# A change to a kernel

A Trainium2 kernel in raw Bass. Each change is traced through the code before it is run; then its result is given, and at the end why.

## The inputs

From the reference program:

~~~python
D_MODEL = 2048
BATCH = 1
SEQ = 512
DEPTH = 2
DEC_BATCH = 8
DEC_SEQ = 1
PAST_LEN = 512
PAGE_SIZE = 128
N_A = DEPTH // 2
N_B = DEPTH - N_A
D_POOL = D_MODEL
POOL_WINDOWS = (2, 4, 8, 16)
N_POOL_GROUPS = len(POOL_WINDOWS)
POOL_GROUP = D_POOL // N_POOL_GROUPS
POOL_BUF = max(POOL_WINDOWS) - 1
HEAD_DIM = 128
N_HEADS = D_MODEL // HEAD_DIM
N_KV = 4
GROUP_REP = N_HEADS // N_KV
D_ATT = N_HEADS * HEAD_DIM
D_KV = N_KV * HEAD_DIM
N_BRANCH = 3
CMP_LEN = 32
CMP_STRIDE = 16
SLC_BLOCK = 64
N_SEL = 8
WINDOW = 512
N_BUCKETS = 32
MAX_DISTANCE = 128
Q_BLOCK = 32
RMS_EPS = 1e-6
SCALE = HEAD_DIM ** -0.5
NEG_INF = -1e30
FORCE_SCORE = 1e9
kernel_name = 'yoco_pool_nsa_decode_step'
~~~

The reference program's inputs, by name, type and shape:

~~~text
x_prompt: float32 [1, 512, 2048]
x_sample: float32 [8, 1, 2048]
state_pool: float32 [1, 8, 15, 2048]
cache_k_cmp: float32 [40, 128, 4, 128]
cache_v_cmp: float32 [40, 128, 4, 128]
cache_k_slc: float32 [40, 128, 4, 128]
cache_v_slc: float32 [40, 128, 4, 128]
state_k_win: float32 [8, 512, 4, 128]
state_v_win: float32 [8, 512, 4, 128]
page_table: int32 [8, 4]
c_prompt: float32 [1, 2048]
c_sample: float32 [8, 2048]
g_norm: float32 [2, 2048]
w_ada: float32 [2, 2048, 6144]
b_ada: float32 [2, 6144]
w_in_a: float32 [1, 2048, 4096]
w_grp: float32 [1, 4, 512, 512]
pool_scale: float32 [1, 2048]
w_out_a: float32 [1, 2048, 2048]
g_kv: float32 [2048]
w_kv: float32 [2048, 3072]
pe_k: float32 [32, 128]
w_ck1: float32 [4096, 128]
w_ck2: float32 [128, 128]
pe_v: float32 [32, 128]
w_cv1: float32 [4096, 128]
w_cv2: float32 [128, 128]
rel_bias: float32 [32, 16]
w_in_b: float32 [1, 2048, 8240]
w_out_b: float32 [1, 2048, 2048]
g_final: float32 [2048]
~~~

## The kernel

This version passes the check below. Parts that the changes do not touch are left out, as marked.

~~~python
from contextlib import ExitStack
import numpy as np
import concourse.bass as bass
from concourse import mybir
F32 = mybir.dt.float32
F32R = mybir.dt.float32r
I32 = mybir.dt.int32
ALU = mybir.AluOpType
ACT = mybir.ActivationFunctionType
AX = mybir.AxisListType
P = 128
DM = 2048
KT = DM // P
TP, TS = 512, 8
T = TP + TS
HT = T // 2
NT = TP // P
ML = 48
NC = 9
NH, NKV, REP, HD = 16, 4, 4, 128
NBR = 3
PB = 15
WINDOWS = (2, 4, 8, 16)
NCMP = 31
CL, CS_ = 32, 16
NPG = 4
GLEN = 1025
# ... lines 28 to 30 left out
C_ID, C_ONE, C_RSUM, C_CNT, C_SELP, C_SEL19, C_OVL, C_IOTA, C_VIS, C_EPS, C_MSK, C_ROW, C_PER = 0, 128, 256, 384, 448, 480, 489, 498, 505, 506, 507, 571, 579
# ... lines 32 to 68 left out
def wait(eng, sem, value):
    if not (isinstance(value, int) and value <= 0):
        eng.wait_ge(sem, value)
class Own:
    def __init__(self, eng, sem):
        self.eng, self.sem, self.base, self.n = eng, sem, 0, 0
# ... lines 75 to 91 left out
def looped(eng, own, turns, body, head=1, tail=0):
    for i in range(head):
        own.turn(i, body)
    if turns > head + tail:
        with eng.Fori(head, turns - tail) as i:
            own.turn(i, body)
# ... lines 98 to 106 stand in the diff
    A = ins
    (y_prompt, y_sample, pool_p, k_cmp_p, v_cmp_p, k_slc_p, v_slc_p, k_win_p, v_win_p,
     pool_s, k_cmp_s, v_cmp_s, k_slc_s, v_slc_s, k_win_s, v_win_s) = outs
    with ExitStack() as ctx:
        def sem(name):
            return ctx.enter_context(nc.semaphore(name))
# ... lines 113 to 115 left out
        cursor = [BASE]
        def place(name, shape, dt=F32):
            n = int(np.prod(shape[1:])) * 4
            t = nc.alloc_sbuf_tensor_at(name, list(shape), dt, offset=cursor[0])
            cursor[0] += (n + 31) // 32 * 32
            return t
        RAW = [place(f"raw{i}", [P, 4, 256]) for i in range(4)]
        HI = [place(f"w_hi{i}", [P, 4, 256], F32R) for i in range(2)]
        LO = [place(f"w_lo{i}", [P, 4, 256], F32R) for i in range(2)]
# ... lines 125 to 131 stand in the diff
        HL = place("h_lo", [P, KT, T], F32R)
        h_end = y_at = cursor[0]
        Y = place("y", [P, KT, T])
        x_at = cursor[0]
        X = place("x", [P, KT, T])
        c_at = cursor[0]
        END = 229368
        cursor[0] = h_at
        CROW = place("c_rows", [NC, DM])
# ... lines 141 to 160 stand in the diff
        HF = [place(f"h_full{i}", [P, T]) for i in range(3)]
        RMS = nc.alloc_sbuf_tensor_at("rms", [P, T], F32, offset=cursor[0] - T * 4)
        c_norm_end = cursor[0]
# ... lines 164 to 180 stand in the diff
        RT = [place(f"resid_tmp{i}", [P, TS]) for i in range(2)]
        ZS = nc.alloc_sbuf_tensor_at("z_pool", [P, KT, T], F32, offset=x_at)
        cursor[0] = c_norm_end
        KS = place("k_slc_T", [P, NKV, T])
# ... lines 185 to 190 left out
        cursor[0] = y_at
# ... lines 192 to 196 left out
        cursor[0] = h_at
# ... lines 198 to 203 left out
        cursor[0] = c_at + TS * P * 4
# ... lines 205 to 210 left out
        cursor[0] = x_at
# ... lines 212 to 218 left out
        cursor[0] = c_at + TS * P * 4
# ... lines 220 to 224 left out
        cursor[0] = keep_end
        SZD = place("z_silu_sample", [P, NBR, NH, TS])
        QD = place("q_sample", [P, NH, TS])
        STAT = place("row_stats", [P, 16])
        GF = nc.alloc_sbuf_tensor_at("gates_T", [48, T], F32, offset=y_at)
        assert cursor[0] <= END, cursor[0]
        cursor[0] = h_at
        cursor[0] = h_at
# ... lines 233 to 240 left out
        SD = [place(f"scores_sample{i}", [P, 513]) for i in range(2)]
        SC = place("scores_cmp", [P, NCMP])
# ... lines 243 to 253 left out
        cursor[0] = x_at
# ... lines 255 to 259 left out
        cursor[0] = y_at
        cursor[0] = h_at
        YN = [place(f"y_rows{i}", [P, DM]) for i in range(5)]
        assert cursor[0] <= h_end
        def bank(name):
            return ctx.enter_context(nc.psum_tensor(name, [P, 512], F32))
        D = [bank(f"acc{i}") for i in range(4)]
        S = [bank(f"work{i}") for i in range(3)]
        O = bank("out_acc")
# ... lines 269 to 272 left out
        vc_scr = dram("vc_scr", (NCMP, NKV * P))
        gd_scr = dram("gd_scr", (NBR, P))
        bd_scr = dram("bd_scr", (P, 513))
# ... lines 276 to 282 stand in the diff
        first_done = sem("first_tile_done")
        acc_free = sem("acc_free")
        own = {e: sem(f"own_{e}") for e in ("act", "dve", "pool", "pe")}
        s_con = sem("consts_in")
        s_rows = sem("setup_rows_in")
        s_x = [sem(f"x_rows_in{i}") for i in range(2)]
        s_rel = sem("rel_in")
        s_negrow = sem("neg_row")
# ... lines 291 to 302 stand in the diff
        sq_ready = sem("square_ready")
        sq_used = sem("square_used")
        rms_ready = sem("rms_ready")
# ... lines 306 to 310 left out
        h_ready = sem("h_ready")
        s_sp = sem("state_rows_in")
        s_ut = sem("u_turned")
        s_ute = sem("u_rows_ready")
# ... lines 315 to 318 left out
        s_x0 = sem("x_first_out")
# ... lines 320 to 382 left out
        def dyn(t, i, n=1):
            return t[:, bass.ds(i, n)] if not isinstance(i, int) else t[:, i:i + n]
        def flat(ap):
            return ap.rearrange("p a n -> p (a n)")
        def cols(w, j, at, n=256):
            w = w.rearrange("(k p) n -> p k n", p=P)[:, 4 * j:4 * j + 4]
            return w[:, :, bass.ds(at, n)] if not isinstance(at, int) else w[:, :, at:at + n]
        w_a, w_oa, w_kv, w_b, w_ob = A["w_in_a"][0], A["w_out_a"][0], A["w_kv"], A["w_in_b"][0], A["w_out_b"][0]
# ... lines 391 to 394 left out
        def _(sp):
            o = Own(sp, own["pe"])
            def load(q, j, src, n=256):
                wait(sp, lo_ready, 4 * q + j - 3)
                sp.dma_start(RAW[j][:, :, 0:n], src).then_inc(raw_full[j], 16)
            def quads(q0, w, n, at=lambda i: i * 256, first=0):
                def body(i):
                    if not (isinstance(i, int) and i < first):
# ... lines 403 to 417 stand in the diff
            quads(Q_OA, w_oa, 8)
            quads(Q_KV, w_kv, 12)
            for j in range(4):
                load(Q_G, j, cols(w_b, j, 4 * DM, 48), 48)
            sp.wait_ge(w_used, 4 * Q_G)
            sp.wait_ge(s_pt, 16)
            def page_loads(i, b, free, value, cache):
                page = [sp.value_load(PTAB[0:1, bass.ds(b * NPG + t, 1)], min_val=0, max_val=cache.shape[0] - 1) for t in range(NPG)]
                wait(sp, free, value)
# ... lines 427 to 444 left out
            def state_load(i, b, state):
                src = state.rearrange("b (t p) g d -> b p t (g d)", p=P)
                src = src[bass.ds(b, 1)] if not isinstance(b, int) else src[b:b + 1]
# ... lines 448 to 473 left out
            for t in range(5):
# ... lines 475 to 478 left out
                sp.dma_start(dst, YN[t][0:rows, :]).then_inc(yn_out, 16)
            sp.wait_ge(yn_out, 80)
        @block.gpsimd
        def _(pool):
            o = Own(pool, own["pool"])
            pool.dma_start(CON[:, :], A["consts"]).then_inc(s_con, 16)
            pool.dma_start(CROW[0:1, :], A["c_prompt"]).then_inc(s_rows, 16)
            pool.dma_start(CROW[1:NC, :], A["c_sample"]).then_inc(s_rows, 16)
# ... lines 487 to 517 stand in the diff
                    pool.wait_ge(tn_ready, KT * a + k + 1)
                    wait(pool, h_ready, KT * a + k - 2)
                    tn, hf = TN[k % 2][:, TP:T], HF[k % 3][:, TP:T]
                    o(nc.gpsimd.tensor_tensor(hf, tn, AMOD[:, l, k, 1:NC], ALU.mult))
                    nc.gpsimd.tensor_tensor(hf, hf, MODT[:, ML * l + k, 1:NC], ALU.add).then_inc(hfs_ready, 1)
            pool.wait_ge(amod, 1)
            apply(0)
# ... lines 525 to 530 stand in the diff
                    pool.dma_start(b_scr[4 * n:4 * n + 4], bass.AP(tensor=g_scr.tensor, offset=4 * n * 2 * GLEN + P,
                                                                   ap=[[2 * GLEN, 4], [-1, P], [1, 512]])).then_inc(s_bscr, 16)
                else:
                    c, b = divmod(n - NH // 4, TS)
                    pool.dma_start((k_win_s, v_win_s)[c][b, 0:TP - 1], A[("state_k_win", "state_v_win")[c]][b, 1:TP]).then_inc(s_copy, 16)
            pool.wait_ge(s_ute, 4)
            pool.dma_start(pool_p[0, 0], UT[0:PB, :]).then_inc(s_uo, 16)
            pool.dma_start(pool_s[0][:, PB - 1, :], UT[PB:PB + TS, :]).then_inc(s_uo, 16)
            for i in range(2):
                o(nc.gpsimd.memset(PAD[i][:, 0:16], 0.0))
            for g, w in enumerate(WINDOWS):
                for k in range(4 * g, 4 * g + 4):
# ... lines 543 to 545 left out
                    src, step = 0, 2
                    while step < w:
                        o(nc.gpsimd.tensor_tensor(PAD[1 - src][:, 16:16 + TP], PAD[src][:, 16:16 + TP], PAD[src][:, 16 - step:16 + TP - step], ALU.add))
                        src, step = 1 - src, 2 * step
# ... lines 550 to 573 left out
            pool.wait_ge(h_ready, 2 * KT)
            for i, n in enumerate("kv"):
                pool.dma_start(W2[i][:, :], A[f"w_c{n}2"]).then_inc(s_cw, 16)
                pool.dma_start(PE_[i][:, :], A[f"pe_{n}"]).then_inc(s_cw, 16)
            for i in range(6):
# ... lines 579 to 584 stand in the diff
            pool.wait_ge(acc_free, 2 * (D_G + 1))
            for br in range(NBR):
# ... lines 587 to 596 left out
            def head_loads(i):
# ... lines 598 to 600 left out
                for br, v in enumerate((kv_out_p[3], kv_out_p[5])):
                    src = gd(v)
                    src = src[bass.ds(g, 1)] if not isinstance(g, int) else src[g:g + 1]
# ... lines 604 to 610 left out
                for u in range(6):
# ... lines 612 to 617 left out
                    else:
                        at = 0
# ... lines 620 to 648 left out
            for br in range(2):
                def probs(i, br=br):
                    for s in range(4):
# ... lines 652 to 656 left out
                        nc.gpsimd.tensor_tensor(cut(PPAD[s % 2]), cut(PTD[br]), mk, ALU.mult).then_inc(pp_ready, 1)
                looped(pool, o, 2, probs)
            pool.wait_ge(ydec, 1)
            pool.dma_start(flat(X[:, :, :]), x_scr).then_inc(s_xb, 16)
            pool.wait_ge(s_copy, 16 * (1 + 2 * TS))
            pool.wait_ge(s_uo, 32)
        @block.scalar
# ... lines 664 to 681 stand in the diff
                wait(act, sq_used, KT * r + k - 1)
                nc.scalar.activation((SQ if r else SQ0)[slot][:, :], dyn(X, k).rearrange("p o t -> p (o t)"), ACT.Square).then_inc(sq_ready, 1)
            def squares(r, i):
                for mm in range(2):
# ... lines 686 to 716 stand in the diff
                for k in range(KT + 1):
                    if k < KT:
                        act.wait_ge(tn_ready, KT * a + k + 1)
                        if a == 3:
                            nc.scalar.activation(X[:, k, :], TN[k % 2][:, :], ACT.Copy, scale=vec(3, k)).then_inc(hf_ready, 1)
# ... lines 722 to 724 left out
                        wait(act, h_ready, KT * a + k - 2)
# ... lines 726 to 744 left out
            def dense_tile(q, d, mm):
                if mm == 0:
                    act.wait_ge(first_done, d + 1)
                else:
                    act.wait_ge(w_used, 4 * q + 4)
# ... lines 750 to 753 left out
            def u_pairs(i):
                for q, j in ahead(Q_U + i):
                    hi(q, j)
# ... lines 757 to 763 stand in the diff
                    hi(q, j)
                for mm in range(2):
                    dense_tile(Q_Z + i, D_Z + i, mm)
# ... lines 767 to 773 stand in the diff
            def y_hi(n, k):
                nc.scalar.activation(HH[:, k, :], Y[:, k, :], ACT.Copy).then_inc(ys_hi, 1)
# ... lines 776 to 791 left out
            def resid_pairs(r, q0, skip):
                def body(i):
                    for q, j in ahead(q0 + i):
                        if not (skip and isinstance(i, int) and i == 7 and j == 0):
                            hi(q, j)
                        if j == 1 and not (isinstance(i, int) and i == 0):
                            squares(r, i - 1)
# ... lines 799 to 804 left out
            for i, dst in enumerate((KCF, VCF, KS, VF, KW, VF)):
                if i == 5:
                    act.wait_ge(kv_tr, 20)
                def kv_pair(pp, i=i, dst=dst):
# ... lines 809 to 811 left out
                    for mm in range(2):
                        dense_tile(q, d, mm)
                        for half in range(2):
                            to = dyn(dst, 2 * pp + mm)[:, :, half * HT:(half + 1) * HT].rearrange("p o t -> p (o t)")
# ... lines 816 to 823 left out
            def pages_out(n, slot, used=None):
# ... lines 825 to 828 left out
                for g in (1, 3):
                    act.wait_ge(ctr, 4 * n + g + 1)
                    nc.scalar.activation(RT_T[slot][:, g, :], S[1][:, :], ACT.Copy).then_inc(ctre[1], 1)
            pages_out(0, 0)
            act.wait_ge(s_pee, 4)
            def hiddens(b):
                for kv in range(2):
                    if not (isinstance(b, int) and 2 * b + kv == 15):
                        pages_out(2 * b + kv + 1, 1 - kv)
                    hidden(2 * b + kv, kv, not (isinstance(b, int) and b == 0))
            looped(act, o, TS, hiddens, 1, 1)
# ... lines 840 to 845 stand in the diff
            act.wait_ge(w_used, 4 * (Q_G + 1))
            for half in range(2):
                last = nc.scalar.activation(GF[:, half * HT:(half + 1) * HT], D[half][0:48, 0:HT], ACT.Sigmoid)
            last.then_inc(acc_free, 2)
            def exps(n, u):
# ... lines 851 to 853 left out
                else:
                    at = 0
                    for t in range(NT):
                        w = P * (t + 1)
                        last = nc.scalar.activation(PR[:, at:at + w], PR[:, at:at + w], ACT.Exp,
                                                    bias=STAT[:, t:t + 1], accum_out=STAT[:, 4 + t:5 + t])
                        at += w
                    last.then_inc(e_done, 1)
            def turned(n, u):
# ... lines 863 to 869 left out
            def heads(i):
                for s in range(17):
                    if s < 16:
                        hi(Q_H + 4 * i + (s + 1) // 4, (s + 1) % 4)
                    if s >= 3 and s % 4 in (3, 0):
                        mm, blk = (0, s // 4) if s % 4 == 3 else (1, s // 4 - 1)
                        dense_tile(Q_H + 4 * i + blk, D_H + 4 * i + blk, mm)
                        if blk == 0:
# ... lines 878 to 880 left out
                            to = dyn(QD, 2 * i + mm).rearrange("p o b -> p (o b)")
                            nc.scalar.activation(to, D[2 * mm + 1][:, TP - HT:HT], ACT.Copy, scale=SCALE).then_inc(acc_free, 1)
                        else:
# ... lines 884 to 886 left out
                            to = dyn(SZD[:, blk - 1], 2 * i + mm).rearrange("p o b -> p (o b)")
# ... lines 888 to 909 left out
            for n in range(3):
                act.wait_ge(sd_step, n + 1)
                src = (SC[:, :], SD[0][:, :], SD[1][:, :])[n]
# ... lines 913 to 921 left out
        def _(dve):
            o = Own(dve, own["dve"])
            V = nc.vector
            def lo(q, j):
                dve.wait_ge(hi_ready, 4 * q + j + 1)
# ... lines 927 to 937 stand in the diff
                    dve.wait_ge(s_t, 2 + 4 * t + k4 + 1)
                    V.tensor_copy(X[:, 4 * k4:4 * k4 + 4, t * P:t * P + n],
                                  S[k4 % 2][:, :].rearrange("p (k t) -> p k t", k=4)[:, :, 0:n]).then_inc(s_te, 1)
            for n in range(6):
                dve.wait_ge(s_t, 22 + n + 1)
# ... lines 943 to 981 stand in the diff
                        t = n % 5
                        rows = P if t < NT else TS
                        dve.wait_ge(yn_tr, n + 1)
                        V.tensor_copy(YN[t][0:rows, 512 * k4:512 * k4 + 512], S[0][0:rows, :]).then_inc(yn_ready[0], 1)
            def apply(a):
                for k in range(KT + 2):
                    if k < KT:
                        if a or k >= 2:
                            dve.wait_ge(hf_ready, KT * a + k - 1)
                            if a in (0, 2):
                                wait(dve, hfs_ready, KT * (a // 2) + k - 1)
                        V.tensor_tensor(TN[k % 2][:, :], X[:, k, :], RSTD[:, :], ALU.mult).then_inc(tn_ready, 1)
                    if a == 3 and k in (7, 11, 15, 17):
                        y_rows({7: 0, 11: 1, 15: 2, 17: 3}[k])
                    if k >= 2 and a < 3:
                        dve.wait_ge(hhi_ready, KT * a + k - 1)
                        V.tensor_tensor(HL[:, k - 2, :], HF[(k - 2) % 3][:, :], HH[:, k - 2, :].bitcast(F32), ALU.subtract).then_inc(h_ready, 1)
            apply(0)
            def los(q0, n):
                def body(i):
# ... lines 1002 to 1008 stand in the diff
            dve.wait_ge(s_ps, 1)
            for g, w in enumerate(WINDOWS):
                us = Y[:, 4 * g:4 * g + 4, TP:T]
                ps = O[:, 32 * g:32 * g + 32].rearrange("p (k b) -> p k b", k=4)
                o(V.tensor_tensor(STMP[:, :, :], ps, us, ALU.add))
                last = V.scalar_tensor_tensor(out=us, in0=STMP[:, :, :], scalar=1.0 / w, in1=us, op0=ALU.mult, op1=ALU.subtract)
# ... lines 1015 to 1021 stand in the diff
            def y_lo(n, k):
                dve.wait_ge(ys_hi, KT * n + k + 1)
                V.tensor_tensor(HL[:, k, :], Y[:, k, :], HH[:, k, :].bitcast(F32), ALU.subtract).then_inc(ys, 1)
            pooled_lo(0)
            pooled_lo(1)
            for n in range(8):
# ... lines 1028 to 1033 stand in the diff
                    else:
                        dve.wait_ge(w_used, 4 * Q_MIX + n + 1)
                    m = 2 * n + mm
# ... lines 1037 to 1045 left out
            def resid(l, q0, d0):
                def body(i):
                    for q, j in ahead(q0 + i):
                        if not (l == 1 and isinstance(i, int) and i == 7 and j == 0):
                            lo(q, j)
                    for mm in range(2):
                        m = 2 * i + mm
                        if mm == 0:
                            dve.wait_ge(first_done, d0 + i + 1)
                        else:
                            dve.wait_ge(w_used, 4 * (q0 + i) + 4)
                        x = dyn(X, m).rearrange("p o t -> p (o t)")
                        gate = dyn(MODT, m + ML * l + 2 * KT).rearrange("p o n -> p (o n)")
                        a, b = D[2 * mm], D[2 * mm + 1]
                        V.scalar_tensor_tensor(out=x[:, 0:HT], in0=a[:, 0:HT], scalar=gate[:, 0:1], in1=x[:, 0:HT], op0=ALU.mult, op1=ALU.add)
                        V.scalar_tensor_tensor(out=x[:, HT:TP], in0=b[:, 0:TP - HT], scalar=gate[:, 0:1], in1=x[:, HT:TP], op0=ALU.mult, op1=ALU.add)
                        dve.wait_ge(acc_free, 2 * (d0 + i) + mm - 1)
                        o(V.tensor_tensor(RT[mm][:, :], b[:, TP - HT:HT], gate[:, 1:NC], ALU.mult))
# ... lines 1064 to 1069 stand in the diff
            for i, src in enumerate((KCF, VCF, KS, VF, KW, VF)):
                los(Q_KV + 2 * i, 2)
                for t in range(5):
# ... lines 1073 to 1127 left out
            W_AT = [0, 1, 3, 6]
            def softmax(i, u):
# ... lines 1130 to 1139 left out
                else:
                    where = (S[1][:, 384:512], S[2][:, 0:256], S[1][:, 0:384], S[0][:, :])
                    V.memset(STAT[:, 12:13], 0.0)
                    for t in range(NT):
                        w = P * (t + 1)
                        at = W_AT[t] * P
# ... lines 1146 to 1149 left out
            def factor(i, u):
# ... lines 1151 to 1155 left out
                at = 2 * i + (br * NH + hh)
# ... lines 1157 to 1162 left out
            def turned(i, u):
# ... lines 1164 to 1267 left out
            apply(3)
        @block.tensor
        def _(pe):
# ... lines 1271 to 1282 stand in the diff
                for k4 in range(4):
                    pe.wait_ge(s_te, 4 * t + k4 + 1)
                    for k in range(4):
# ... lines 1286 to 1291 stand in the diff
                pe.wait_ge(s_te, 21 + n)
                at = (n // 3) * GLEN + (n % 3) * 512
# ... lines 1294 to 1336 stand in the diff
                    for half in range(2):
                        last = mm_(out[half][0:n, 0:HT], part[slot][:, kk, cols_], src[:, k, half * HT:(half + 1) * HT],
                                   start=(first and part is HI and src is hi_src), stop=(end and part is LO))
                return last
            def quad(q, d, j, ready=None):
                pe.wait_ge(lo_ready, 4 * q + j + 1)
                if ready is not None:
                    pe.wait_ge(ready[0], ready[1] + 4 * (j + 1))
                for mm in range(2):
                    if j == 0:
                        wait(pe, acc_free, 2 * d + mm - 1)
                    for kk in range(4):
                        last = products(D[2 * mm:2 * mm + 2], j % 2, kk, mm, HH, HL, 4 * j + kk, j == 0 and kk == 0, j == 3 and kk == 3)
                    if mm == 0 and j == 3:
                        last.then_inc(first_done, 1)
                last.then_inc(w_used, 1)
            def pairs(q0, d0, n, ready):
                def body(i):
# ... lines 1355 to 1363 stand in the diff
                for k in range(4):
                    last = tr(S[k4 % 2][0:23, P * k:P * k + P], Y[:, 4 * k4 + k, TP - PB:T], ident)
                last.then_inc(s_ut, 1)
            pe.wait_ge(s_sp, 16)
            for k in range(KT):
# ... lines 1369 to 1375 stand in the diff
                    pe.wait_ge(s_pl, g + 1)
                pe.wait_ge(lo_ready, 4 * Q_MIX + n + 1)
                for mm in range(2):
                    pe.wait_ge(acc_free, 2 * (D_MIX + n) + mm - 1)
                    for kk in range(4):
                        last = products(D[2 * mm:2 * mm + 2], n % 2, kk, mm, PHI[g % 2], PLO[g % 2], kk, kk == 0, kk == 3)
# ... lines 1382 to 1387 stand in the diff
                        quad(q0 + i, d0 + i, j, ready if isinstance(i, int) and i == 0 else None)
                        if j == 2 and not (isinstance(i, int) and i == 0):
                            for mm in range(2):
                                stat(r, 2 * (i - 1) + mm, mm)
# ... lines 1392 to 1418 left out
            def hidden(n, kv, src, peeled=False):
                wait(pe, csr, n)
                for l in range(CL):
                    at = [src[:, :, l:l + 16 * (NCMP - 1) + 1:16]]
# ... lines 1423 to 1439 left out
            for l in range(CL):
                for kv in range(2):
                    r = 64 * kv + 32 * (l % 2)
                    last = mm_(O[r:r + 1, 0:P], PET[kv][:, l:l + 1], W1[kv][:, l, :], start=(l < 2), stop=(l >= CL - 2),
                               skip_group_check=True, tile_position=(0, r))
# ... lines 1445 to 1479 left out
            def scores(i, u):
# ... lines 1481 to 1489 left out
                if br == 0:
                    at = g * NCMP
# ... lines 1492 to 1503 left out
            W_AT = [0, 1, 3, 6]
            def turn(i, u):
# ... lines 1506 to 1510 left out
                else:
                    for b, at, j in ((0, 0, 0), (1, 0, 1), (1, 3, 3), (2, 0, 2)):
                        for t in range(j, NT):
                            c = (at + t - j) * P
                            src = (W_AT[t] + j) * P
# ... lines 1516 to 1635 left out
def kernel(**inputs):
# ... lines 1637 to 1642 left out
    ins = {n: nc.dram_tensor(f"in_{n}", a.shape, mybir.dt.from_np(a.dtype), kind="ExternalInput").ap() for n, a in arrays.items()}
# ... lines 1644 to 1647 left out
~~~

## The check

Each version is built for the chip and then run in the instruction-level simulator with its race detector on. The run must end, and the outputs must be finite and agree with the reference within bounds. A version can fail by a data race, a semaphore race, a deadlock, NaN or inf, wrong values, a read of memory that it has not written, or a refusal by the build. The simulator fills memory that was never written with NaN and refuses most reads of bytes that still belong to an earlier tile.

## Change 1, to the kernel above

~~~diff
--- before.py
+++ after.py
@@ -98,9 +98,18 @@
     for i in range(turns - tail, turns):
         own.turn(i, body)
     own.ended(turns)
-Q_ADA, Q_U, Q_Z, Q_MIX, Q_OA, Q_KV, Q_G, Q_H, Q_OB = 0, 48, 56, 64, 66, 74, 86, 87, 119
+Q_U, Q_Z, Q_MIX, Q_OA, Q_KV, Q_G, Q_H, Q_OB = 0, 8, 16, 18, 26, 38, 39, 71
 D_U, D_Z, D_MIX, D_OA, D_KV, D_G, D_H, D_OB = 0, 8, 16, 24, 32, 44, 45, 77
-Q_END = 127
+Q_END = 79
+N_SEC, SEC = 6, 32
+N_FIRST = 2 * SEC
+RING0, RING = 12, 4
+def ada_tile_at(n):
+    s, r = divmod(n, SEC)
+    if n < N_FIRST:
+        return s, r // KT, r % KT, n % RING0, n // RING0 + 1
+    b = (n - N_FIRST) % RING
+    return s, r // KT, r % KT, b, (N_FIRST - 1 - b) // RING0 + 1 + (n - N_FIRST) // RING + 1
 def ahead(q):
     return [(q, 1), (q, 2), (q, 3), (q + 1, 0)]
 def build(nc, ins, outs):
@@ -125,7 +134,7 @@
         CON = place("consts", [P, NCONST])
         MODT = place("modT", [P, 2 * ML, NC])
         AMOD = place("a_mod", [P, 2, KT, NC])
-        VECT = place("vecT", [P, 80])
+        VECT = place("vecT", [P, 176])
         PTAB = place("page_tab", [1, 32], I32)
         h_at = cursor[0]
         HH = place("h_hi", [P, KT, T], F32R)
@@ -141,20 +150,19 @@
         CSIL = place("c_silu", [NC, DM])
         XN = [place(f"x_nat{i}", [P, DM]) for i in range(2)]
         VEC = place("vec_rows", [80, P])
+        BROW = place("b_ada_rows", [96, P])
         RELA = place("rel_rows", [33, NH])
         ONEH = place("onehots", [33, 2 * GLEN])
         GROW = place("bias_rows", [NH, 2 * GLEN])
+        SQ0 = [place(f"squares_x{i}", [P, T]) for i in range(2)]
         assert cursor[0] <= h_end
+        cursor[0] = c_at + 7 * T * 4
+        ADA = [place(f"ada{i}", [P, 4, 256]) for i in range(RING)]
+        CTF = place("c_cols", [P, KT, 32])
+        assert cursor[0] <= (END - 2112) // 32 * 32
         cursor[0] = y_at
-        CST = place("c_split", [P, KT, P], F32R)
-        CTF = place("c_cols", [P, KT, NC])
-        MROW = place("mod_rows", [19, 2, 256])
-        RAW += [place(f"raw{i}", [P, 4, 256]) for i in range(4, 8)]
-        SQ0 = [place(f"squares_x{i}", [P, T]) for i in range(2)]
+        ADA += [place(f"ada{i}", [P, 4, 256]) for i in range(RING, RING0)]
         assert cursor[0] <= x_at
-        cursor[0] = c_at
-        HI += [place(f"w_hi{i}", [P, 4, 256], F32R) for i in range(2, 4)]
-        LO += [place(f"w_lo{i}", [P, 4, 256], F32R) for i in range(2, 4)]
         cursor[0] = c_at
         SQ = [place(f"squares{i}", [P, T]) for i in range(2)]
         TN = [place(f"normed{i}", [P, T]) for i in range(2)]
@@ -164,17 +172,19 @@
         RSTD = nc.alloc_sbuf_tensor_at("rstd", [P, T], F32, offset=(END - 2112) // 32 * 32)
         c_top = (END - 2112) // 32 * 32
         assert cursor[0] <= c_top
+        MROW0 = nc.alloc_sbuf_tensor_at("mod_rows0", [P, 512], F32, offset=c_norm_end - T * 4)
+        MROW1 = nc.alloc_sbuf_tensor_at("mod_rows1", [P, 512], F32, offset=c_top)
         cursor[0] = c_at
         PHI = [place("pooled_hi0", [P, 4, T], F32R)]
         PLO = [place("pooled_lo0", [P, 4, T], F32R)]
         PHI += [place("pooled_hi1", [P, 4, T], F32R)]
         PLO += [place("pooled_lo1", [P, 4, T], F32R)]
         assert cursor[0] <= END, cursor[0]
-        cursor[0] = c_at + 2 * 4 * T * 4
-        SPN = place("state_rows", [TS * PB, DM])
+        SPN = nc.alloc_sbuf_tensor_at("state_rows", [TS * PB, DM], F32, offset=x_at)
+        cursor[0] = c_at + DM * 4
         PAD = [place(f"window_sum{i}", [P, 16 + TP]) for i in range(2)]
         STMP = place("sample_tmp", [P, 4, TS])
-        assert cursor[0] <= END, cursor[0]
+        assert cursor[0] <= c_norm_end, cursor[0]
         UT = nc.alloc_sbuf_tensor_at("u_rows", [23, DM], F32, offset=c_at)
         cursor[0] = c_at
         cursor[0] = c_at + 2 * T * 4
@@ -276,7 +286,10 @@
         bcd_scr = dram("bcd_scr", (P, NCMP))
         ident = CON[:, C_ID:C_ID + P]
         ones = CON[:, C_ONE:C_ONE + P]
-        raw_full = [sem(f"raw_full{i}") for i in range(8)]
+        raw_full = [sem(f"raw_full{i}") for i in range(4)]
+        a_full = [sem(f"ada_full{i}") for i in range(RING0)]
+        a_used = sem("ada_used")
+        ms_ready = sem("mod_rows_ready")
         hi_ready = sem("hi_ready")
         lo_ready = sem("lo_ready")
         w_used = sem("w_used")
@@ -291,12 +304,9 @@
         s_t = sem("setup_transposed")
         s_te = sem("setup_copied")
         s_csil = sem("c_silu_done")
-        s_cz = sem("c_split_zero")
-        s_cs = sem("c_split_done")
+        s_cz = sem("c_cols_zero")
         s_gscr = sem("bias_rows_out")
         s_bscr = sem("bias_tables_out")
-        mr_ready = sem("mod_rows_ready")
-        s_brow = [sem(f"b_row_in{i}") for i in range(2)]
         tr_done = sem("mod_turned")
         mt_ready = sem("mod_ready")
         amod = sem("a_mod_ready")
@@ -403,15 +413,23 @@
                         for j in range(4):
                             load(q0 + i, j, cols(w, j, at(i)))
                 looped(sp, o, n, body)
-            for l in range(2):
-                def ada(i, l=l):
-                    for s in range(2):
-                        for j in range(4):
-                            wait(sp, lo_ready, 4 * (2 * i + s + 24 * l) + j - 7)
-                            sp.dma_start(RAW[4 * s + j][:, :, :], cols(A["w_ada"][l], j, (2 * i + s) * 256)).then_inc(raw_full[4 * s + j], 16)
-                looped(sp, o, 12, ada)
-            quads(Q_U, w_a, 8)
-            quads(Q_Z, w_a, 8, lambda i: DM + i * 256)
+            def ada_load(n):
+                s, half, k, b, _ = ada_tile_at(n)
+                wait(sp, a_used, n + 1 - (RING0 if n < N_FIRST else RING))
+                src = A["w_ada"][s // 3][P * k:P * k + P, DM * (s % 3):DM * (s % 3) + DM]
+                src = src.rearrange("p (g h n) -> p g h n", g=4, h=2)[:, :, half, :]
+                sp.dma_start(ADA[b][:, :, :], src).then_inc(a_full[b], 16)
+            for n in range(N_FIRST):
+                if n == N_FIRST - 8:
+                    for j in range(4):
+                        load(Q_U, j, cols(w_a, j, 0))
+                ada_load(n)
+            for q in range(16):
+                for j in range(4):
+                    if q < 15:
+                        load(Q_U + q + 1, j, cols(w_a, j, (q + 1) * 256))
+                    ada_load(N_FIRST + 8 * q + 2 * j)
+                    ada_load(N_FIRST + 8 * q + 2 * j + 1)
             for g in range(4):
                 for c in range(2):
                     load(Q_MIX + g // 2, 2 * (g % 2) + c, cols(A["w_grp"][0][g], 0, 256 * c))
@@ -487,31 +505,19 @@
             for v, src in enumerate((A["g_norm"][0:1], A["g_norm"][1:2], A["g_kv"].rearrange("(o n) -> o n", o=1),
                                      A["g_final"].rearrange("(o n) -> o n", o=1), A["pool_scale"])):
                 pool.dma_start(VEC[KT * v:KT * v + KT, :], src.rearrange("o (k p) -> (o k) p", p=P)).then_inc(s_rows, 16)
+            pool.dma_start(BROW[:, :], A["b_ada"].rearrange("l (k p) -> (l k) p", p=P)).then_inc(s_rows, 16)
             pool.dma_start(RELA[0:32, :], A["rel_bias"]).then_inc(s_rel, 16)
             pool.dma_start(ONEH[:, :], A["onehots"]).then_inc(s_rel, 16)
             pool.dma_start(PTAB[:, :], A["page_table"].rearrange("b n -> (b n)").rearrange("(o n) -> o n", o=1)).then_inc(s_pt, 16)
-            nc.gpsimd.memset(CST[:, :, :].bitcast(F32), 0.0).then_inc(s_cz, 1)
+            nc.gpsimd.memset(CTF[:, :, :], 0.0).then_inc(s_cz, 1)
             for t in range(5):
                 if t >= 2:
                     pool.wait_ge(s_t, 2 + 4 * (t - 1))
                 src = A["x_prompt"][0][t * P:(t + 1) * P] if t < NT else A["x_sample"].rearrange("b s d -> (b s) d")
                 pool.dma_start(XN[t % 2][0:src.shape[0], :], src).then_inc(s_x[t % 2], 16)
-            pool.dma_start(SPN[:, :], A["state_pool"][0].rearrange("b t d -> (b t) d")).then_inc(s_sp, 16)
             pool.wait_ge(s_te, 2 + 20 + 6)
             pool.dma_start(g_scr, GROW[:, :]).then_inc(s_gscr, 16)
             pool.wait_ge(s_gscr, 16)
-            def b_rows(l):
-                def body(i):
-                    for s in range(2):
-                        p = 2 * i + s + 24 * l
-                        wait(pool, tr_done, p - 1)
-                        b = A["b_ada"][l:l + 1]
-                        at = (2 * i + s) * 256
-                        b = b[:, bass.ds(at, 256)] if not isinstance(at, int) else b[:, at:at + 256]
-                        pool.dma_start(MROW[18:19, s, :], b).then_inc(s_brow[s], 16)
-                return body
-            for l in range(2):
-                looped(pool, o, 12, b_rows(l))
             def apply(a):
                 l = (0, None, 1)[a]
                 for k in range(KT):
@@ -525,6 +531,8 @@
             pool.dma_start(x_scr, flat(X[:, :, :])).then_inc(s_x0, 16)
             pool.dma_start(c_scr, bass.AP(tensor=g_scr.tensor, offset=GLEN + 481, ap=[[2 * GLEN, NH], [-16, NCMP], [1, TP]])).then_inc(s_bscr, 16)
             pool.dma_start(pool_s[0][:, 0:PB - 1, :], A["state_pool"][0][:, 1:PB, :]).then_inc(s_copy, 16)
+            pool.wait_ge(s_x0, 16)
+            pool.dma_start(SPN[:, :], A["state_pool"][0].rearrange("b t d -> (b t) d")).then_inc(s_sp, 16)
             for n in range(NH // 4 + 2 * TS):
                 pool.wait_ge(w_used, 4 * Q_U + n + 1)
                 if n < NH // 4:
@@ -579,6 +587,7 @@
                 kv_rows(i)
             pool.wait_ge(cout, 18)
             pool.dma_start(vc_scr, VCP[:, :, :].rearrange("p g d -> p (g d)")).then_inc(s_vcp, 16)
+            pool.wait_ge(amod, 2)
             apply(2)
             pool.wait_ge(tn_ready, 3 * KT)
             pool.dma_start(x_scr, flat(X[:, :, :])).then_inc(s_xs, 16)
@@ -664,18 +673,15 @@
         def _(act):
             o = Own(act, own["act"])
             def hi(q, j):
-                act.wait_ge(raw_full[j], 16 * (q - 23))
+                act.wait_ge(raw_full[j], 16 * (q + 1))
                 wait(act, w_used, 4 * q + j - 1)
                 nc.scalar.activation(HI[j % 2][:, :, :], RAW[j][:, :, :], ACT.Copy).then_inc(hi_ready, 1)
-            act.wait_ge(s_rows, 16 * 7)
+            act.wait_ge(s_rows, 16 * 8)
             nc.scalar.activation(CSIL[:, :], CROW[:, :], ACT.Silu).then_inc(s_csil, 1)
-            act.wait_ge(s_te, 2)
-            act.wait_ge(s_cz, 1)
-            nc.scalar.activation(CST[:, :, 0:NC], CTF[:, :, :], ACT.Copy).then_inc(s_cs, 1)
-            def mod_rows(p, s):
-                act.wait_ge(w_used, 4 * p + 4)
-                wait(act, tr_done, p - 1)
-                nc.scalar.activation(MROW[0:18, s, :], D[s][0:18, 0:256], ACT.Copy).then_inc(mr_ready, 1)
+            def mod_rows(s):
+                act.wait_ge(a_used, SEC * (s + 1))
+                wait(act, tr_done, s)
+                nc.scalar.activation((MROW0 if s < 2 else MROW1)[:, :], S[2][:, :], ACT.Copy).then_inc(ms_ready, 1)
             def square(r, k, slot):
                 if r:
                     act.wait_ge(acc_free, 2 * (0, D_OA, D_OB)[r] + k + 1)
@@ -686,31 +692,18 @@
                     square(r, 2 * i + mm, mm)
             def rms(r):
                 act.wait_ge(sq_used, KT * (r + 1))
-                bank, to = (S, RMS) if r else ((O, S[2]), RSTD)
+                bank, to = (S, RMS) if r else (D, RSTD)
                 for half in range(2):
                     last = nc.scalar.activation(to[:, half * HT:(half + 1) * HT], bank[half][:, 0:HT], ACT.Sqrt,
                                                 scale=1.0 / DM, bias=CON[:, C_EPS:C_EPS + 1])
                 last.then_inc(rms_ready, 1)
-            def ada(l, i0=0, stats=False):
-                def body(i):
-                    i = i + i0
-                    for s in range(2):
-                        p = 2 * i + s + 24 * l
-                        for j in range(4):
-                            act.wait_ge(raw_full[4 * s + j], 16 * (i + 12 * l + 1))
-                            wait(act, w_used, 4 * p + j - 3)
-                            nc.scalar.activation(HI[j][:, :, :], RAW[4 * s + j][:, :, :], ACT.Copy).then_inc(hi_ready, 1)
-                            if j == 1 and not (isinstance(p, int) and p == 0):
-                                mod_rows(p - 1, 1 - s)
-                            if j == 2 and stats:
-                                square(0, 2 * i + s, s)
-                return body
-            looped(act, o, 12, ada(0))
             act.wait_ge(s_te, 22)
-            looped(act, o, 8, ada(1, 0, True), 1, 1)
+            for k in range(KT):
+                square(0, k, k % 2)
+                if k == 1:
+                    mod_rows(0)
             rms(0)
-            looped(act, o, 4, ada(1, 8))
-            mod_rows(47, 1)
+            mod_rows(1)
             hi(Q_U, 0)
             def apply(a):
                 l = (0, None, 1, None)[a]
@@ -757,7 +750,10 @@
                 for mm in range(2):
                     dense_tile(Q_U + i, D_U + i, mm)
                     evac(dyn(Y, 2 * i + mm).rearrange("p o t -> p (o t)"), mm)
-            looped(act, o, 8, u_pairs)
+            for i in range(8):
+                u_pairs(i)
+                if i % 4 == 3:
+                    mod_rows(2 + i // 4)
             act.wait_ge(s_x0, 16)
             def z_pairs(i):
                 for q, j in ahead(Q_Z + i):
@@ -767,7 +763,10 @@
                     for half, h in enumerate(halves(dyn(ZS, 2 * i + mm).rearrange("p o t -> p (o t)"))):
                         last = nc.scalar.activation(h, D[2 * mm + half][:, 0:HT], ACT.Silu)
                     last.then_inc(acc_free, 1)
-            looped(act, o, 8, z_pairs)
+            for i in range(8):
+                z_pairs(i)
+                if i % 4 == 3:
+                    mod_rows(4 + i // 4)
             def pooled_hi(g):
                 wait(act, w_used, 4 * Q_MIX + 2 * (g - 1))
                 nc.scalar.activation(PHI[g % 2][:, :, :], Y[:, 4 * g:4 * g + 4, :], ACT.Copy).then_inc(s_ph, 1)
@@ -840,6 +839,7 @@
             for kv in range(2):
                 hidden(16 + kv, kv, True)
             act.wait_ge(cw2, 18)
+            act.wait_ge(amod, 2)
             apply(2)
             for q, j in ahead(Q_G):
                 hi(q, j)
@@ -927,11 +927,10 @@
                 V.tensor_tensor(LO[j % 2][:, :, :], RAW[j][:, :, :], HI[j % 2][:, :, :].bitcast(F32), ALU.subtract).then_inc(lo_ready, 1)
             V.memset(RELA[32:33, :], NEG).then_inc(s_negrow, 1)
             dve.wait_ge(s_t, 1)
-            V.tensor_copy(VECT[:, :], S[0][:, 0:80]).then_inc(s_te, 1)
+            V.tensor_copy(VECT[:, :], S[0][:, 0:176]).then_inc(s_te, 1)
             dve.wait_ge(s_t, 2)
-            V.tensor_copy(flat(CTF[:, :, :]), S[1][:, 0:KT * NC]).then_inc(s_te, 1)
-            dve.wait_ge(s_cs, 1)
-            V.tensor_tensor(CST[:, :, NC:2 * NC], CTF[:, :, :], CST[:, :, 0:NC].bitcast(F32), ALU.subtract).then_inc(s_cs, 1)
+            dve.wait_ge(s_cz, 1)
+            V.tensor_copy(CTF[:, :, 0:NC], S[1][:, 0:KT * NC].rearrange("p (k n) -> p k n", n=NC)).then_inc(s_te, 1)
             for t in range(5):
                 n = P if t < NT else TS
                 for k4 in range(4):
@@ -943,39 +942,26 @@
                 at = (n // 3) * GLEN + (n % 3) * 512
                 w = min(512, GLEN - (n % 3) * 512)
                 V.tensor_copy(GROW[:, at:at + w], S[n % 2][0:NH, 0:w]).then_inc(s_te, 1)
-            def mod_out(p, s):
-                dve.wait_ge(tr_done, p + 1)
-                V.tensor_copy(dyn(MODT, 2 * p, 2), S[s][:, 0:2 * NC].rearrange("p (a n) -> p a n", a=2)).then_inc(mt_ready, 1)
+            def mod_out(s):
+                dve.wait_ge(tr_done, s + 1)
+                bias = VECT[:, 80 + KT * s:80 + KT * s + KT].rearrange("p (g j) -> p j g", g=4)
+                V.tensor_tensor(MODT[:, KT * s:KT * s + KT, :].rearrange("p (g j) n -> p j g n", g=4),
+                                S[0][:, :].rearrange("p (j g n) -> p j g n", j=4, g=4)[:, :, :, 0:NC],
+                                bias.unsqueeze(3).broadcast_to([P, 4, 4, NC]), ALU.add).then_inc(mt_ready, 1)
+            def scales(l):
+                dve.wait_ge(mt_ready, 3 * l + 2)
+                o(V.tensor_scalar(AMOD[:, l, :, :], MODT[:, ML * l + KT:ML * l + 2 * KT, :], 1.0, None, ALU.add))
+                V.tensor_tensor(AMOD[:, l, :, :], AMOD[:, l, :, :],
+                                VECT[:, KT * l:KT * l + KT].unsqueeze(2).broadcast_to([P, KT, NC]), ALU.mult).then_inc(amod, 1)
             def rstd(r):
                 dve.wait_ge(rms_ready, r + 1)
                 V.reciprocal(RSTD[:, :], (RMS if r else RSTD)[:, :]).then_inc(rstd_ready, 1)
                 dve.wait_ge(rstd_ready, r + 1)
-            def ada(l, i0=0, stats=False):
-                def body(i):
-                    i = i + i0
-                    for s in range(2):
-                        p = 2 * i + s + 24 * l
-                        for j in range(4):
-                            dve.wait_ge(hi_ready, 4 * p + j + 1)
-                            V.tensor_tensor(LO[j][:, :, :], RAW[4 * s + j][:, :, :], HI[j][:, :, :].bitcast(F32), ALU.subtract).then_inc(lo_ready, 1)
-                            if j == 2 and not (isinstance(p, int) and p == 0):
-                                mod_out(p - 1, 1 - s)
-                return body
-            looped(dve, o, 12, ada(0))
-            looped(dve, o, 8, ada(1, 0, True), 1, 1)
+            mod_out(0)
             rstd(0)
-            looped(dve, o, 4, ada(1, 8))
-            mod_out(47, 1)
+            mod_out(1)
+            scales(0)
             lo(Q_U, 0)
-            dve.wait_ge(mt_ready, 48)
-            last = None
-            for l in range(2):
-                if last is not None:
-                    o(last)
-                o(V.tensor_scalar(AMOD[:, l, :, :], MODT[:, ML * l + KT:ML * l + 2 * KT, :], 1.0, None, ALU.add))
-                last = V.tensor_tensor(AMOD[:, l, :, :], AMOD[:, l, :, :],
-                                       VECT[:, KT * l:KT * l + KT].unsqueeze(2).broadcast_to([P, KT, NC]), ALU.mult)
-            last.then_inc(amod, 1)
             def y_rows(k4):
                 for n in range(5 * k4, 5 * k4 + 5):
                     if n % 2 == 0:
@@ -1002,7 +988,15 @@
                     for q, j in ahead(q0 + i):
                         lo(q, j)
                 looped(dve, o, n, body)
-            los(Q_U, 8)
+            def los_mods(q0, turned):
+                for i in range(8):
+                    for q, j in ahead(q0 + i):
+                        lo(q, j)
+                        if i in turned and j == 1:
+                            mod_out(turned[i])
+                            if turned[i] == 4:
+                                scales(1)
+            los_mods(Q_U, {4: 2})
             for k4 in range(4):
                 dve.wait_ge(s_ut, k4 + 1)
                 V.tensor_copy(UT[:, 512 * k4:512 * k4 + 512], S[k4 % 2][0:23, :]).then_inc(s_ute, 1)
@@ -1015,7 +1009,7 @@
                 if g < 3:
                     o(last)
             last.then_inc(s_pooled_s, 1)
-            los(Q_Z, 8)
+            los_mods(Q_Z, {0: 3, 4: 4})
             def pooled_lo(g):
                 dve.wait_ge(s_ph, g + 1)
                 V.tensor_tensor(PLO[g % 2][:, :, :], Y[:, 4 * g:4 * g + 4, :], PHI[g % 2][:, :, :].bitcast(F32), ALU.subtract).then_inc(s_pl, 1)
@@ -1028,6 +1022,8 @@
                 if n in (2, 4):
                     pooled_lo(n // 2 + 1)
                 lo(Q_MIX + (n + 1) // 4, (n + 1) % 4)
+                if n == 1:
+                    mod_out(5)
                 for mm in range(2):
                     if mm == 0:
                         dve.wait_ge(first_done, D_MIX + n + 1)
@@ -1064,6 +1060,7 @@
                         V.tensor_tensor(x[:, TP:T], x[:, TP:T], RT[mm][:, :], ALU.add).then_inc(acc_free, 1)
                 return body
             dve.wait_ge(s_x1, 16)
+            dve.wait_ge(mt_ready, 6)
             looped(dve, o, 8, resid(0, Q_OA, D_OA))
             rstd(1)
             apply(1)
@@ -1271,12 +1268,28 @@
             o = Own(pe, own["pe"])
             mm_, tr = nc.tensor.matmul, nc.tensor.transpose
             pe.wait_ge(s_con, 16)
-            pe.wait_ge(s_rows, 16 * 7)
-            tr(S[0][:, 0:80], VEC[:, :], ident[0:80, 0:80]).then_inc(s_t, 1)
+            pe.wait_ge(s_rows, 16 * 8)
+            tr(S[0][:, 0:80], VEC[:, :], ident[0:80, 0:80])
+            tr(S[0][:, 80:176], BROW[:, :], ident[0:96, 0:96]).then_inc(s_t, 1)
             pe.wait_ge(s_csil, 1)
             for k in range(KT):
                 last = tr(S[1][:, NC * k:NC * k + NC], CSIL[:, P * k:P * k + P], ident[0:NC, 0:NC])
             last.then_inc(s_t, 1)
+            def ada_tile(n):
+                s, half, k, b, filled = ada_tile_at(n)
+                pe.wait_ge(a_full[b], 16 * filled)
+                if n % SEC == 0:
+                    wait(pe, ms_ready, s)
+                for g in range(4):
+                    last = mm_(S[2][32 * g:32 * g + 32, 256 * half:256 * half + 256], CTF[:, k, :], ADA[b][:, g, :],
+                               start=(k == 0), stop=(k == KT - 1), skip_group_check=True)
+                last.then_inc(a_used, 1)
+            def mod_turn(s):
+                pe.wait_ge(ms_ready, s + 1)
+                wait(pe, mt_ready, s)
+                for j in range(4):
+                    last = tr(S[0][:, P * j:P * j + P], (MROW0 if s < 2 else MROW1)[:, P * j:P * j + P], ident)
+                last.then_inc(tr_done, 1)
             for t in range(5):
                 rows = P if t < NT else TS
                 pe.wait_ge(s_x[t % 2], 16 * (t // 2 + 1))
@@ -1286,6 +1299,10 @@
                         at = (4 * k4 + k) * P
                         last = tr(S[k4 % 2][:, P * k:P * k + rows], XN[t % 2][0:rows, at:at + P], ident[0:rows, 0:rows])
                     last.then_inc(s_t, 1)
+                    pe.wait_ge(s_te, 2)
+                    at = 4 * t + k4
+                    for n in range(3 * at // 2, 3 * (at + 1) // 2):
+                        ada_tile(n)
             pe.wait_ge(s_rel, 32)
             pe.wait_ge(s_negrow, 1)
             for n in range(6):
@@ -1294,43 +1311,22 @@
                 w = min(512, GLEN - (n % 3) * 512)
                 mm_(S[n % 2][0:NH, 0:w], RELA[:, :], ONEH[:, at:at + w], start=True, stop=True).then_inc(s_t, 1)
             pe.wait_ge(s_te, 28)
-            pe.wait_ge(s_cs, 2)
-            def turn_rows(p, i, s, l):
-                pe.wait_ge(mr_ready, p + 1)
-                pe.wait_ge(s_brow[s], 16 * (i + 1 + 12 * l))
-                wait(pe, mt_ready, p - 1)
-                for h in range(2):
-                    last = mm_(S[s][:, NC * h:NC * h + NC], MROW[0:19, s, P * h:P * h + P],
-                               CON[0:19, C_SEL19:C_SEL19 + NC], start=True, stop=True)
-                last.then_inc(tr_done, 1)
             def stat(r, k, par):
                 pe.wait_ge(sq_ready, KT * r + k + 1)
                 first, end = isinstance(k, int) and k == 0, isinstance(k, int) and k == KT - 1
                 for half in range(2):
-                    last = mm_(((S if r else (O, S[2]))[half])[:, 0:HT], ones, (SQ if r else SQ0)[par][:, half * HT:(half + 1) * HT], start=first, stop=end)
+                    last = mm_(((S if r else D)[half])[:, 0:HT], ones, (SQ if r else SQ0)[par][:, half * HT:(half + 1) * HT], start=first, stop=end)
                 last.then_inc(sq_used, 1)
-            def ada(l, i0=0, stats=False):
-                def body(i):
-                    i = i + i0
-                    for s in range(2):
-                        p = 2 * i + s + 24 * l
-                        wait(pe, mr_ready, p - 1)
-                        for j in range(4):
-                            pe.wait_ge(lo_ready, 4 * p + j + 1)
-                            for kk in range(4):
-                                k = 4 * j + kk
-                                mm_(D[s][:, 0:256], CST[:, k, :], HI[j][:, kk, :], start=(k == 0), stop=False)
-                                last = mm_(D[s][:, 0:256], CST[:, k, :], LO[j][:, kk, :], start=False, stop=(k == KT - 1))
-                            last.then_inc(w_used, 1)
-                            if j == 1 and not (isinstance(p, int) and p == 0):
-                                turn_rows(p - 1, i - 1 + s, 1 - s, l)
-                            if j == 3 and stats:
-                                stat(0, 2 * i + s, s)
-                return body
-            looped(pe, o, 12, ada(0))
-            looped(pe, o, 8, ada(1, 0, True), 1, 1)
-            looped(pe, o, 4, ada(1, 8))
-            turn_rows(47, 11, 1, 1)
+            ada_tile(SEC - 2)
+            ada_tile(SEC - 1)
+            for k in range(KT):
+                stat(0, k, k % 2)
+                if k == 2:
+                    mod_turn(0)
+                for n in range(2):
+                    ada_tile(SEC + 2 * k + n)
+            mod_turn(1)
+            pe.wait_ge(rms_ready, 1)
             def products(out, slot, kk, mm, hi_src, lo_src, k, first, end, n=P):
                 cols_ = slice(mm * P, mm * P + n)
                 for part, src in ((HI, hi_src), (HI, lo_src), (LO, hi_src)):
@@ -1355,9 +1351,16 @@
                     for j in range(4):
                         quad(q0 + i, d0 + i, j, ready if isinstance(i, int) and i == 0 else None)
                 looped(pe, o, n, body)
-            pairs(Q_U, D_U, 8, (h_ready, 0))
+            def pairs_mods(q0, d0, n0, ready, turned):
+                for i in range(8):
+                    for j in range(4):
+                        quad(q0 + i, d0 + i, j, ready if i == 0 else None)
+                        for n in range(2):
+                            ada_tile(n0 + 8 * i + 2 * j + n)
+                        if i in turned and j == 0:
+                            mod_turn(turned[i])
+            pairs_mods(Q_U, D_U, N_FIRST, (h_ready, 0), {4: 2})
             pe.wait_ge(acc_free, 16)
-            pe.wait_ge(rms_ready, 1)
             for k4 in range(4):
                 if k4 >= 2:
                     pe.wait_ge(s_ute, k4 - 1)
@@ -1369,7 +1372,8 @@
                 last = mm_(O[:, 8 * k:8 * k + 8], SPN[:, P * k:P * k + P], CON[0:TS * PB, C_SELP + 8 * (k // 4):C_SELP + 8 * (k // 4) + 8],
                            start=True, stop=True)
             last.then_inc(s_ps, 1)
-            pairs(Q_Z, D_Z, 8, None)
+            pe.wait_ge(s_ute, 4)
+            pairs_mods(Q_Z, D_Z, N_FIRST + 64, None, {0: 3, 4: 4})
             for n in range(8):
                 g = n // 2
                 if n % 2 == 0:
@@ -1382,6 +1386,8 @@
                     if mm == 0:
                         last.then_inc(first_done, 1)
                 last.then_inc(w_used, 1)
+                if n == 0:
+                    mod_turn(5)
             def resid_pairs(r, q0, d0, ready):
                 def body(i):
                     for j in range(4):
~~~

### Trace

1. The diff in order.
- Q_ numbers shift (Q_U = 0). `ada_tile_at` defines 6 sections of 32 tiles, ring 12 then 4.
- VECT grows to 176 columns. The h region gains BROW and SQ0. ADA[0..3] and CTF sit at c_at + 14560, ADA[4..11] at y_at.
- MROW0 lies on HF[2], MROW1 on RSTD. SPN moves to x_at; PAD and STMP move below c_norm_end.
- New semaphores: a_full, a_used, ms_ready.
- SP interleaves tile loads with U and Z weights. Pool drops b_rows, loads b_ada once, and loads SPN after s_x0.
- ACT gains `mod_rows(s)`; first statistics move to D[0], D[1].
- DVE gains `mod_out(s)`, `scales(l)`, `los_mods`.
- PE gains `ada_tile`, `mod_turn`, `pairs_mods`.

2. Ring. Tile n < 64 waits a_used >= n - 11, so tile 12 waits 1, after tile 0. At 64, b = 0: the last user is tile 60, requiring 61, and the wait is 64 - 3 = 61. At 67, b = 3: last user 63, wait 64. At 191 the wait is 188, after tile 187. Fill counts: b = 0 had 0, 12, 24, 36, 48, 60, six fills; for n = 64 `(63 - 0)//12 + 1 + 0 + 1` is 7. Never are two loads in flight on one a_full.

3. Does the arithmetic survive the new layout? A load takes column 512g + 256·half + c. PE writes `S[2][32 * g:32 * g + 32, 256 * half:256 * half + 256]`. `mod_turn` gives S[0][p, 128j + 32g + n] for column 512g + 128j + p, so k = 4g + j. `mod_out` reads (j g n) and writes MODT "(g j)", the same k. Bias row 16s + 4g + j lands in VECT column 80 + that row; 2 × 48 = 96 rows match. b_ada is the eighth s_rows increment, matching 16 * 8.

4. Does `start=(k == 0)` of half 1 damage half 0? PSUM notes in the Trainium skill say first_mm clears has_written bits over bank × written quadrants, not data. Half 0 has finished k = 15 by then, and the four g groups are in different quadrants, so nothing accumulating is lost. `mod_rows` reads all 128 partitions and 512 columns; each is written because CTF has 32 columns, memset to zero, with 0:9 copied after s_cz. Both operands are F32. The output at partition 96 has no explicit `tile_position`; whether the builder infers it is not printed.

5. Opening schedule. The 20 transpose trips issue tiles 0; 1,2; ...; 28,29, then 30 and 31. `pe.wait_ge(s_te, 2)` comes before each, so CTF is ready. At k = 0, tile 32 waits ms_ready >= 1; ACT can run squares 0 and 1 without sq_used, then `mod_rows(0)` with a_used = 32. At k = 2, square 2 needs sq_used 1, already posted. Tile 63 is issued at k = 15. ACT then takes rms, and `mod_rows(1)` with a_used 64 and tr_done 1. `mod_turn(1)` needs mt_ready 1, which `mod_out(0)` posts before DVE's rstd wait. No circle.

6. Could U's quads overwrite statistics in D before ACT reads them? `pe.wait_ge(rms_ready, 1)` now precedes U. S[2] is guarded at each section start by ms_ready >= s.

7. U and Z interleave. SP at (q, j) needs lo(q, j), then a_used for the tiles four back, issued after quad (q, j - 2) or earlier. PE's quad(q, j) needs lo(q, j), at j = 0 also acc_free from ACT's evacuation of the pair before, and in U's first trip h_ready. At i = 3, ACT evacuates and blocks in `mod_rows(2)` for 96; tiles 94, 95 follow quad(3,3), whose lo is already possible. Tile 96 waits ms_ready 3, then `mod_turn(2)` runs; DVE has issued lo(4,0), lo(4,1) and waits for tr_done 3. hi(4,1) needs w_used 16, reached. At the last trip hi(Q_MIX, 0) needs SP past tile 191, requiring tile 187 after quad(15,1), independent of that hi. `raw_full` at 16(q + 1) counts one load per q and j.

8. S[0] reuse. UT transposes reuse S[0] after `mod_out(2)`; later quads needed lo issued after it. Before Z, `pe.wait_ge(s_ute, 4)` covers UT reads before `mod_turn(3)`. `mod_turn(4)` waits mt_ready 4 and `mod_turn(5)` waits 5; `mod_out(5)` at n = 1 follows PE's n = 0 work, so no bank conflict and no wait cycle.

9. Shared bytes.
- MROW0 on HF[2]: Pool waits amod 1, which follows mt_ready 2; ACT waits tn_ready, issued by DVE after `scales(0)`.
- MROW1 on RSTD: `mod_rows(2)` needs a_used 96, after quads that needed h_ready 16, hence after RSTD's last read; rstd(1) comes after tr_done 6.
- SPN on X: Pool's `apply` saw tn_ready 16, so X reads are done, and s_x0 ends the DMA read. ZS writes wait first_done of Z, which PE posts after its SPN matmuls; matmuls complete in program order by the skill's TensorE page.
- ADA[4..11] on Y: U evacuations wait first_done, after tile 63.
- PHI/PLO on ADA and CTF: ACT has passed a_used 192 in `mod_rows(5)`.
- PAD is now c_at + 8192..12416, over PHI[0]'s last 128 bytes and PLO[0]. Formerly it met PHI[1]'s last 128 bytes and PLO[1]. Is Pool done with PAD before `pooled_hi(0)`? The deciding waits are in left-out lines; nothing printed shows a violation.

10. Modulation consumers. `apply(2)` gains amod 2 on Pool and ACT; that follows mt_ready 5. `resid(0)` waits mt_ready 6, covering gate section 2. All indices match ML*l.

11. Space. The h region sums to 4·8192 + 512 + 512 + 64 + 8224 + 8224 + 4160 = 54464, under 66560. ADA at y is 32768, under 33280. CTF must end by 227232, at c_at + 32992. BASE and NCONST are not printed, so that assert cannot be formed. PLO[1] ends 288 bytes beyond CTF and could meet MROW1 only if c_at lies in the last 288 bytes below the limit.

12. Ranking: no fault is established. The riskiest new access is SPN over X and under ZS, closed by `pool.wait_ge(s_x0, 16)` and by ACT's first_done wait. Residual doubts are the PAD move with its unseen wait, the unprinted space total and the inferred tile position. The forecast is a pass.

Verdict before the run: it passes the check (chance of passing: 69 in 100).

### Result

The version passed the check. It also gave the right result on a Trainium2 chip.

## Why change 1 passed

A near version failed with a data race:

~~~text
RaceCondition: Single-core race (core 0)
READ(c_cols_81) without proper synchronization with prior op WRITE(c_cols_81) which is Pool instruction #17, but this READ is only synchronized with Pool instructions through #4.
Prior Instruction I-2321 :  PL Memset out=[dt.float32@c_cols_81_set:[[512, 128], [1, 512]]] mode=Const constant=0  update:S[c_cols_zero]++1
Current Instruction I-7018 :  PE Matmult wait:S[ada_full0]>=16 out=[dt.float32@work2_set:[[512, 32], [1, 256]]] in=[dt.float32@ada0_77_set:[[1024, 128], [1, 256]], dt.float32@c_cols_81_set:[[512, 128], [1, 32]]] start_tensor_calc=True stop_tensor_calc=False tile_size=(128, 32) tile_position=(0, 0) 
~~~

From that version to this one:

~~~diff
--- before.py
+++ after.py
@@ -701,5 +701,6 @@
             for k in range(KT):
                 square(0, k, k % 2)
-            mod_rows(0)
+                if k == 1:
+                    mod_rows(0)
             rms(0)
             mod_rows(1)
@@ -1299,6 +1300,8 @@
                         last = tr(S[k4 % 2][:, P * k:P * k + rows], XN[t % 2][0:rows, at:at + P], ident[0:rows, 0:rows])
                     last.then_inc(s_t, 1)
-                    for n in range(2):
-                        ada_tile(8 * t + 2 * k4 + n)
+                    pe.wait_ge(s_te, 2)
+                    at = 4 * t + k4
+                    for n in range(3 * at // 2, 3 * (at + 1) // 2):
+                        ada_tile(n)
             pe.wait_ge(s_rel, 32)
             pe.wait_ge(s_negrow, 1)
@@ -1315,9 +1318,12 @@
                     last = mm_(((S if r else D)[half])[:, 0:HT], ones, (SQ if r else SQ0)[par][:, half * HT:(half + 1) * HT], start=first, stop=end)
                 last.then_inc(sq_used, 1)
-            mod_turn(0)
+            ada_tile(SEC - 2)
+            ada_tile(SEC - 1)
             for k in range(KT):
                 stat(0, k, k % 2)
-                for n in range(40 + 3 * k // 2, 40 + 3 * (k + 1) // 2):
-                    ada_tile(n)
+                if k == 2:
+                    mod_turn(0)
+                for n in range(2):
+                    ada_tile(SEC + 2 * k + n)
             mod_turn(1)
             pe.wait_ge(rms_ready, 1)
~~~

PE's first modulation tile reads `CTF[:, k, :]` during the first transpose trip. Pool writes those bytes with `nc.gpsimd.memset(CTF[:, :, :], 0.0).then_inc(s_cz, 1)`, and DVE then writes columns 0 to 8 after `dve.wait_ge(s_cz, 1)`. That copy posts the second s_te increment. The line that keeps the read right is `pe.wait_ge(s_te, 2)`, placed before the tiles: it orders PE after the copy and, through DVE's wait, after the memset.

The near version lacks that line. Its only s_te wait before the tiles, `pe.wait_ge(s_te, 4 * t + k4 + 1)`, asks for 1 on the first trip, which is only the VECT copy. From the second trip it asks for 2 or more, so only the first trip's tiles are exposed.

The message names the pair: the Pool Memset on c_cols that updates c_cols_zero, and a PE Matmult that waits for ada_full0 >= 16 and writes 32 partitions of work2 with start_tensor_calc=True. That is tile 0, k = 0. `a_full` proves only that the weights landed. The deciding rule comes from the message, a read not synchronized with a prior write, and agrees with the architecture page's statement that engines synchronize only through semaphores.

The trace in hindsight. Step 5 decided it, quoting `pe.wait_ge(s_te, 2)` before tiles 0; 1,2; up to 28,29; step 4 supplied the link to s_cz, though the last step ranked SPN over X as riskier. Recounts agree: waits 61 and 188, seventh fill at tile 64, 54464 bytes in the h region, 288 bytes past CTF. Step 9 did not list STMP, whose 128 bytes from c_at + 12416 overlap MROW0 from c_at + 12480; MROW0 is finished by then. Step 9's PAD question rested on left-out waits, step 11 on unprinted BASE and NCONST, step 4 on an inferred tile position. The build accepted the space and position, and the simulator's detector and the chip run each found no fault from PAD.

To carry over. When an operand's preparation moves to other engines and its first reader is interleaved into an earlier loop, check that the first trip's semaphore value covers the last write to that operand, since a wait that grows with the trip may cover only later trips.
